# A change to a kernel

A Trainium2 kernel in raw Bass. Each change is traced through the code before it is run; then its result is given, and at the end why.

## The inputs

From the reference program:

~~~python
D_MODEL = 2048
BATCH = 1
SEQ = 256
DEPTH = 1
GRID_W = 64
CTX_LEN = 256
EPS = 1e-6
F32 = jnp.float32
SSD_D_INNER = 2048
SSD_HEADDIM = 64
SSD_HEADS = SSD_D_INNER // SSD_HEADDIM
SSD_GROUPS = 4
SSD_STATE = 128
SSD_CHUNK = 128
SSD_CONV = 5
SSD_GN = SSD_GROUPS * SSD_STATE
SSD_XBC = SSD_D_INNER + 2 * SSD_GN
HY_WIDTH = 2048
HY_ORDER = 2
HY_SHORT = 3
HY_EMB = 33
HY_BANDS = (HY_EMB - 1) // 2
HY_FILTER_HIDDEN = 64
HY_DECAY_TARGET = 1e-2
HY_FAST_DECAY_PCT = 0.3
HY_SLOW_DECAY_PCT = 1.5
N_BRANCH = 2
COL_Z = 0
COL_XBC = COL_Z + SSD_D_INNER
COL_DT = COL_XBC + SSD_XBC
COL_HY = COL_DT + 2 * SSD_HEADS
COL_GATE = COL_HY + (HY_ORDER + 1) * HY_WIDTH
IN_COLS = COL_GATE + N_BRANCH * D_MODEL
MOE_GROUPS = 4
MOE_PER_GROUP = 4
MOE_EXPERTS = MOE_GROUPS * MOE_PER_GROUP
MOE_HIDDEN = 512
MOE_TOPK = 2
kernel_name = 'hybrid_ssd_hyena_hmoe_dit_block'
~~~

The reference program's inputs, by name, type and shape:

~~~text
x: float32 [1, 256, 2048]
c: float32 [1, 2048]
ctx: float32 [1, 256, 2048]
c_ctx: float32 [2048]
ada_w: float32 [1, 2048, 12288]
ada_b: float32 [1, 12288]
norm1_g: float32 [1, 2048]
w_in: float32 [1, 2048, 15424]
ssd_conv_w: float32 [1, 5, 3072]
ssd_conv_b: float32 [1, 3072]
ssd_dt_bias: float32 [1, 2, 32]
ssd_a_log: float32 [1, 2, 32]
ssd_d: float32 [1, 32]
ssd_norm_g: float32 [1, 2048]
w_ssd_out: float32 [1, 2048, 2048]
hy_conv_w: float32 [1, 3, 6144]
hy_conv_b: float32 [1, 6144]
hy_f_w1: float32 [1, 33, 64]
hy_f_b1: float32 [1, 64]
hy_f_freq1: float32 [1, 64]
hy_f_w2: float32 [1, 64, 64]
hy_f_b2: float32 [1, 64]
hy_f_freq2: float32 [1, 64]
hy_f_w3: float32 [1, 64, 8192]
hy_bias: float32 [1, 2, 2048]
w_hy_out: float32 [1, 2048, 2048]
gate_b: float32 [1, 4096]
w_o: float32 [1, 2048, 2048]
norm2_g: float32 [1, 2048]
moe_w_rg: float32 [1, 2048, 4]
moe_b_rg: float32 [1, 4]
moe_w_re: float32 [1, 2048, 16]
moe_b_re: float32 [1, 16]
moe_w_gate: float32 [1, 16, 2048, 512]
moe_w_up: float32 [1, 16, 2048, 512]
moe_w_down: float32 [1, 16, 512, 2048]
final_g: float32 [2048]
~~~

## The kernel

This version passes the check below. Parts that the changes do not touch are left out, as marked.

~~~python
import math
from contextlib import ExitStack
import numpy as np
import concourse.bass as bass
from concourse import mybir
F32 = mybir.dt.float32
F32R = mybir.dt.float32r
ACT = mybir.ActivationFunctionType
ALU = mybir.AluOpType
AX_X = mybir.AxisListType.X
ds = bass.ds
P = 128
D = 2048
L = 256
KT = D // P
# ... lines 16 to 32 left out
SUB = 1024
RAW, HL = 8, 4
# ... lines 35 to 42 left out
VEC_AT, _n = {}, 0
for _name, _rows in VEC_ROWS:
    VEC_AT[_name] = _n
# ... lines 46 to 68 left out
    at = L / 2 - 0.5 - n
# ... lines 70 to 83 left out
        self.sem, self.base, self.i, self.per, self.local = sem, 0, None, 0, 0
# ... lines 85 to 88 left out
    def at(self, back=0):
# ... lines 90 to 94 left out
        self.base, self.local, self.i, self.per = self.base + self.local - start * per, 0, i, per
    def leave(self, end):
        assert self.local == self.per, (self.local, self.per)
        self.base, self.local, self.i = self.base + end * self.per, 0, None
# ... lines 99 to 102 left out
class Stream:
    def __init__(self, k, sem):
        self.k, self.done = k, 0
        self.full = [sem(f"raw_full{s}") for s in range(RAW)]
        self.w_used, self.hi_ready, self.lo_ready = sem("w_used"), sem("hi_ready"), sem("lo_ready")
        self.base = 0
# ... lines 109 to 114 left out
    def load(self, sp, j, src):
        sp.dma_start(self.slot(j, src.shape[1]), src).then_inc(self.full[j % RAW], 16)
    def wait_full(self, eng, i, per, j):
        eng.wait_ge(self.full[j % RAW], i * (16 * per // RAW) + 16 * (self.done // RAW + j // RAW + 1))
    def feed(self, sp, iters, per, src, used, following, start=0):
        base = self.base if used is self.lo_ready else 0
# ... lines 121 to 135 left out
    def split_hi(self, act, i, per, j):
        self.wait_full(act, i, per, j)
        act.wait_ge(self.w_used, i * per + (j + 1 + self.base))
        act.activation(self.k.w_hi[:, j % HL, :], self.k.raw[:, j % RAW, :], ACT.Copy).then_inc(self.hi_ready, 1)
    def split_lo(self, dve, i, per, j):
        dve.wait_ge(self.hi_ready, i * per + (j + 1 + self.base))
        dve.tensor_tensor(self.k.w_lo[:, j % HL, :], self.k.raw[:, j % RAW, :],
                          self.k.w_hi[:, j % HL, :].bitcast(F32), ALU.subtract).then_inc(self.lo_ready, 1)
# ... lines 144 to 147 left out
def build(nc, io, consts):
    ctx = ExitStack()
    with ctx:
        k = Box()
        addr = [(nc.sbuf_base + 63) // 64 * 64]
        end = nc.sbuf_usable_end
        def place(name, shape, dt=F32, at=None):
            size = -(-4 * int(np.prod(shape[1:])) // 32) * 32
            where = addr[0] if at is None else at
            t = nc.alloc_sbuf_tensor_at(name, list(shape), dt, offset=where)
            assert where + size <= end, (name, where + size - end)
            if at is None:
                addr[0] += size
            k.where[name] = (where, where + size)
            return t
        def after(name):
            return k.where[name][1]
        def sem(name):
            return ctx.enter_context(nc.semaphore(name))
        def sems(phase, *names):
            return [sem(f"{phase}_{n}") for n in names]
        k.where = {}
        k.own = Steps(sem("dve_own"))
        k.psum = [ctx.enter_context(nc.psum_tensor(f"bank{b}", [P, 512], F32)) for b in range(8)]
        k.raw = place("raw", [P, RAW, SUB])
        k.w_hi = place("w_hi", [P, HL, SUB], F32R)
        k.w_lo = place("w_lo", [P, HL, SUB], F32R)
        h_both = place("h", [P, 2, 2, KT, L], F32R)
        k.h_hi, k.h_lo = h_both[:, 0], h_both[:, 1]
        for part, name in enumerate(("h_hi", "h_lo")):
            start = k.where["h"][0] + part * 4 * 2 * KT * L
            k.where[name] = (start, start + 4 * 2 * KT * L)
        k.tri = place("tri", [P, 6, P])
        k.ident, k.upper, k.lower, k.below, k.above, k.ones = (k.tri[:, n, :] for n in range(6))
        k.vcol = place("vcol", [P, VEC_SLOTS * P])
        k.modc = place("modc", [P, 2, KT, 2])
# ... lines 184 to 189 stand in the diff
            c = VEC_AT[name] + tile
            return k.vcol[:, c:c + 1] if of is None else k.vcol[of, c:c + 1]
        ada_w = wview(io["ada_w"][0])
        w_in = wview(io["w_in"][0])
        def ada_src(i, j):
            return ada_w[:, j // 2:j // 2 + 1, ds(i * D + (j % 2) * SUB, SUB)]
        def ada_strips(pe, bank, j, w):
# ... lines 197 to 221 left out
        full = place("p1_full", [P, 4, 512], at=k.where["p1_toks"][0])
# ... lines 223 to 263 left out
        with nc.Block() as block:
# ... lines 265 to 417 left out
            def _(act):
                own = Steps(s.act)
                def slab_high(m):
                    n = place1[PROJ, m, 0]
                    act.wait_ge(st.full[n % RAW], 16 * (n // RAW + 1))
                    act.wait_ge(st.w_used, m + 1)
                    act.activation(k.w_hi[:, m % HL, :], k.raw[:, n % RAW, :], ACT.Copy).then_inc(st.hi_ready, 1)
# ... lines 425 to 431 left out
                act.wait_ge(s.cols, 3)
# ... lines 433 to 438 stand in the diff
                        act.wait_ge(s.in_ctx, 16)
# ... lines 440 to 446 left out
                act.activation(wdt_s[:, :, 0:64], wdt[:], ACT.Copy).then_inc(s.cact, 1)
                for kt in range(KT):
                    act.wait_ge(s.tokT, kt + 1)
                    act.activation(xt[:, :, kt, :], k.psum[kt % 4][:].rearrange("p (v n) -> p v n", v=2),
                                   ACT.Copy).then_inc(s.xt, 1)
# ... lines 452 to 465 left out
            def _(dve):
# ... lines 467 to 472 left out
                dve.tensor_copy(k.vcol[:, 0:2 * KT], k.psum[4][:, 0:2 * KT]).then_inc(s.cols, 1)
                def slab_low(m):
                    n = place1[PROJ, m, 0]
                    dve.wait_ge(st.hi_ready, m + 1)
                    dve.tensor_tensor(k.w_lo[:, m % HL, :], k.raw[:, n % RAW, :], k.w_hi[:, m % HL, :].bitcast(F32),
                                      ALU.subtract).then_inc(st.lo_ready, 1)
# ... lines 479 to 570 left out
        gacc = place("p2_gacc", [P, 2, 512], at=k.where["ct"][0])
        grow = place("p2_grow", [P, 512], at=k.where["p2_dtx"][0])
        ada_rows = nc.dram_tensor("ada_rows", (1, 4 * D), F32, kind="Internal").ap()
        k.ada_rows = ada_rows[0]
        BESIDE = 2
# ... lines 576 to 579 left out
        def beside_src(n):
# ... lines 581 to 583 left out
            return ada_w[:, 2 * j:2 * j + 2, 2 * D + 512 * i:2 * D + 512 * (i + 1)]
        def beside_full(eng, i, pos):
            eng.wait_ge(st.full[pos % RAW], i * 32 + 16 * (st.done // RAW - 1 + pos // RAW))
# ... lines 587 to 593 stand in the diff
            @block.sync
            def _(sp):
                sp.dma_start(bc[:, 0:2, :], io["ssd_dt_bias"].rearrange("a b h -> a (b h)")[0]
                             .partition_broadcast(P).rearrange("p (b h) -> p b h", b=2)).then_inc(s.bc, 16)
                sp.dma_start(bc[:, 2:4, :], io["ssd_a_log"].rearrange("a b h -> a (b h)")[0]
                             .partition_broadcast(P).rearrange("p (b h) -> p b h", b=2)).then_inc(s.bc, 16)
                sp.dma_start(bc[:, 4, :], io["ssd_d"][0].partition_broadcast(P)).then_inc(s.bc, 16)
                for n in range(RAW, len(order2) + RAW):
                    kind, i, j = order2[n - RAW]
# ... lines 603 to 609 stand in the diff
                pool.memset(pad[:], 0.0).then_inc(s.zeroed, 1)
                pool.tensor_tensor(halves[:], k.ident[:, 0:64], k.ident[:, 64:P], ALU.add).then_inc(s.zeroed, 1)
# ... lines 612 to 618 stand in the diff
                        pool.wait_ge(s.gbias, 16 * m)
# ... lines 620 to 626 stand in the diff
                start_sum(2)
                store_sum(0)
# ... lines 629 to 631 left out
                pool.wait_ge(k.ada_stored, 64)
            @block.tensor
            def _(pe):
# ... lines 635 to 666 left out
                def project(i, p, both, between):
                    pe.wait_ge(s.padded, i * 4 + 2 * p + 2)
                    n = 512 if both else L
                    for q in range(4):
                        j = 4 * p + q
                        pe.wait_ge(st.lo_ready, i * 8 + j + 1 + st.base)
# ... lines 673 to 679 left out
                        mm.then_inc(st.w_used, 1)
# ... lines 681 to 693 left out
                def second_turn():
                    pe.wait_ge(s.exps, 1)
# ... lines 696 to 704 stand in the diff
                        turn(i - 1, 1)
                    if beside:
                        beside_sum(i - 1)
# ... lines 708 to 720 stand in the diff
                act.sem_inc(s.padded, 4)
                act.sem_inc(s.silud, 2)
                act.wait_ge(s.zeroed, 1)
                def copy_out(i, p, both):
                    act.wait_ge(st.w_used, i * 8 + 4 * p + 4 + HL + st.base)
# ... lines 726 to 754 left out
                def decay_exps():
# ... lines 756 to 758 left out
                    act.activation(ex[:, 4:6, :], ex[:, 4:6, :], ACT.Exp).then_inc(s.exps, 1)
                def split(i, j):
                    beside_full(act, i, 2 * j)
# ... lines 762 to 771 stand in the diff
                    for j in (1, 2):
# ... lines 773 to 783 left out
                act.wait_ge(st.w_used, 8 + HL)
# ... lines 785 to 804 left out
            def _(dve):
# ... lines 806 to 864 left out
                def decay_rest():
# ... lines 866 to 871 left out
                    dve.wait_ge(s.exps, 1)
                    own.own(dve, dve.tensor_tensor(ex[:, 2:6, :], ex[:, 2:6, :], dtr[:], ALU.mult))
                def split(i, j):
                    dve.wait_ge(st.hi_ready, i * 8 + (j + 1 + st.base))
                    dve.tensor_tensor(k.w_lo[:, j % HL, :], k.raw[:, 2 * j % RAW, :],
                                      k.w_hi[:, j % HL, :].bitcast(F32), ALU.subtract).then_inc(st.lo_ready, 1)
                def beside(i, j):
                    m = i - BESIDE
                    pos = 2 * j + 1
                    beside_full(dve, i, pos)
                    if j == 0:
                        dve.wait_ge(s.gbias, 16 * (m + 1))
                    w = st.slot(pos, 2)
# ... lines 885 to 893 stand in the diff
                        beside(i, j)
                    tokens(i - 1, 0)
                    conv(i - 1, 1, True)
                    for j in range(4, 8):
                        split(i, j)
                        beside(i, j)
# ... lines 900 to 938 left out
        arow = place("p3_arow", [P, 512], at=hi0 + 3 * 4 * SUB)
        brow = place("p3_brow", [P, 512], at=after("p3_arow"))
        assert after("p3_brow") <= after("w_hi")
        s = Box()
        (s.ada_used, s.ada_row, s.ada_made, s.staged, s.cb, s.xw, s.states, s.hin, s.yoff, s.spans, s.spans_b,
         s.between, s.dec, s.mix, s.ydiag, s.ydone) = sems(
# ... lines 945 to 951 stand in the diff
                for n in range(RAW, 32 * VECTORS + RAW):
                    sp.wait_ge(s.ada_used, n - RAW + 1)
                    st.load(sp, n, ada_src(3 + n // 32, n % 32) if n < 32 * VECTORS else z_src(0, n - 32 * VECTORS))
            @block.gpsimd
            def _(pool):
# ... lines 957 to 959 left out
                for g in range(VECTORS):
                    pool.dma_start(brow[0:P:32, :], ada_b[:, ds((g + 1) * D, D)].rearrange("a (n c) -> (a n) c", n=4)
                                   ).then_inc(k.ada_stored, 16)
                    pool.wait_ge(k.ada_stored, 64 + g * 32 + 16)
# ... lines 964 to 966 left out
                    pool.dma_start(ada_rows[:, ds((g + 1) * D, D)].rearrange("a (n c) -> (a n) c", n=4), arow[0:P:32, :]
                                   ).then_inc(k.ada_stored, 16)
                    pool.wait_ge(k.ada_stored, 64 + g * 32 + 32)
                    pool.sem_inc(s.ada_made, 1)
            @block.tensor
            def _(pe):
                for g in range(GROUPS):
                    def ada(first, end):
                        for j in range(2 * first, 2 * end):
                            n = PER_PASS * g + j
                            if n % 32 == 0:
# ... lines 978 to 996 stand in the diff
                        pe.wait_ge(s.spans, g * 4 + z + 1)
# ... lines 998 to 1014 left out
                    def carried():
                        pe.wait_ge(s.hin, g + 1)
# ... lines 1017 to 1040 stand in the diff
                def vector_row(v):
                    act.wait_ge(s.ada_used, 32 * v + 32)
                    act.wait_ge(s.ada_made, 2 * v + 2)
                    act.activation(arow[:], k.psum[0][:], ACT.Copy).then_inc(s.ada_row, 1)
                for g in range(GROUPS):
                    act.wait_ge(s.ydone, g + 1)
                    act.activation(bgt[:], k.xbc_act[:, ds(g, 1), 0:L].rearrange("p a n -> p (a n)"), ACT.Copy)
                    act.activation(cgt[:], k.ct[:, ds(g, 1), :].rearrange("p a n -> p (a n)"),
                                   ACT.Copy).then_inc(s.staged, 1)
# ... lines 1050 to 1057 left out
                    def decays(z):
                        act.wait_ge(s.between, g * 4 + z + 1)
                        if z >= 2:
                            act.wait_ge(s.mix, g * 4 + z - 1)
                        act.activation(dec[:, z % 2, :, :].rearrange("p h n -> p (h n)"), k.psum[6 + z % 2][:],
# ... lines 1063 to 1080 stand in the diff
                dve.sem_inc(s.ydone, 1)
                def heads(table, n, col, g):
# ... lines 1083 to 1085 left out
                with dve.Fori(0, GROUPS) as g:
# ... lines 1087 to 1155 left out
                        dve.wait_ge(s.ydiag, g * 4 + 2 * c + 2)
                        own.inc(dve.tensor_tensor(y, y, k.psum[5 - 4 * c][:], ALU.add))
# ... lines 1158 to 1164 stand in the diff
        gz = place("p4_gz", [P, TT, GC], at=low)
# ... lines 1166 to 1168 left out
        k.merged = place("merged", [P, KT, L], at=cl)
        z = Box()
        (z.gate, z.yz, z.sq, z.ms, z.root, z.scaled, z.turned, z.full, z.hi, z.lo, z.sig, z.kept, z.kept0) = sems(
# ... lines 1172 to 1199 left out
        hyo_src = gate_out_src(1, wview(io["w_hy_out"][0]))
# ... lines 1201 to 1227 left out
        with nc.Block() as block:
# ... lines 1229 to 1281 left out
            def _(pe):
# ... lines 1283 to 1338 left out
                def project(b):
# ... lines 1340 to 1343 left out
                    for q in range(4):
                        j = HY0 + 4 * b + q
                        pe.wait_ge(st.lo_ready, j + 1 + st.base)
                        for c in range(2):
                            bank = k.psum[2 * (b % 2) + c]
# ... lines 1349 to 1722 left out
        def wo_src(i, j):
            return row_src(w_o, 0, 512, i, j)
        WO0, MOE0 = 64, 96
# ... lines 1726 to 1748 left out
        lt = place("lt", [P, KT, P], F32R, at=after("mt_hi"))
# ... lines 1750 to 1782 left out
        (s.gated, s.merged, s.in_b, s.in_c, s.in_g, s.hi9, s.lo9, s.read, s.xd) = sems(
            "p7", "gated", "merged", "in_b", "in_c", "in_g", "hi9", "lo9", "read", "xd")
        (s.in_r, s.norm, s.h2, s.turned, s.xt, s.wrs, s.ones_mm, s.raw, s.diag, s.full, s.hi, s.lo,
         s.made, s.ract, s.first, s.picks, s.picked, s.gx, s.lt_hi, s.lt_lo, s.turnp) = sems(
            "p10", "in_r", "norm", "h2", "turned", "xt", "wrs", "ones_mm", "raw", "diag", "full", "hi",
            "lo", "made", "ract", "first", "picks", "picked", "gx", "lt_hi", "lt_lo", "turnp")
        (s.silud, s.hid, s.hidt, s.hidt_hi, s.hidt_lo, s.summed, s.lread, s.spread,
         s.added, s.lhi, s.gfold, s.gs, s.hsm) = sems(
            "p11", "silud", "hid", "hidt", "hidt_hi", "hidt_lo", "summed", "lread",
            "spread", "added", "lhi", "gfold", "gs", "hsm")
        s.ready, s.stored = sems("p12", "ready", "stored")
# ... lines 1794 to 1799 stand in the diff
            return (e % 2, e // 2) if e < BOTH else (e // PER, e % PER)
# ... lines 1801 to 1823 left out
        place_of = {slab: n for n, slab in enumerate(order)}
        def gate_slab(e, q):
            return MOE0 + place_of[GATE, e, q]
        def up_slab(e, q):
# ... lines 1828 to 1834 stand in the diff
            kind, e, q = order[n - MOE0]
            g, m = who(e)
            if kind == DOWN:
                a = w_down[:, ds(base[g] + m, 1)][:, :, 2 * (q % 2):2 * (q % 2) + 2, (q // 2) * 512:(q // 2 + 1) * 512]
            else:
                a = (w_up if kind == UP else w_gate)[:, ds(base[g] + m, 1)][:, :, 2 * q:2 * q + 2, :]
            return a.rearrange("p e k f -> p (e k) f")
# ... lines 1842 to 1850 stand in the diff
                    if n == gate_slab(1, 0):
                        sp.wait_ge(s.first, 2)
# ... lines 1853 to 1859 stand in the diff
                            sp.wait_ge(s.ready, 4 + h + 1)
                        else:
                            sp.wait_ge(s.norm, 19 + h + 1)
                        cols = slice(h * SUB, (h + 1) * SUB)
                        sp.dma_start(io["out"][0, t * P:(t + 1) * P, cols], k.x[:, t, cols]).then_inc(s.stored, 16)
                sp.wait_ge(s.stored, 16 * 4)
            @block.gpsimd
            def _(pool):
                for n, src in enumerate((k.ada_rows[D:2 * D], k.ada_rows[2 * D:3 * D], io["norm2_g"][0])):
                    pool.dma_start(rows8[n * KT:(n + 1) * KT, :], src.rearrange("(r m) -> r m", m=P)).then_inc(s.in_c, 16)
                pool.dma_start(wr[:, :, 0:MG], wview(io["moe_w_rg"][0])).then_inc(s.in_c, 16)
                pool.dma_start(wr[:, :, MG:], wview(io["moe_w_re"][0])).then_inc(s.in_c, 16)
                pool.dma_start(br[:, 0:MG], io["moe_b_rg"][0].partition_broadcast(P)).then_inc(s.in_c, 16)
                pool.dma_start(br[:, MG:], io["moe_b_re"][0].partition_broadcast(P)).then_inc(s.in_c, 16)
                pool.dma_start(slots[:], consts["slots"]).then_inc(s.in_r, 16)
                pool.dma_start(k.above, consts["tri"][:, 4, :]).then_inc(s.in_r, 16)
                for m in range(4):
                    pool.memset(rpri[:, m:m + 1], float(m + 1))
# ... lines 1878 to 1886 stand in the diff
                pool.dma_start(fin[:], io["final_g"][0].partition_broadcast(P)).then_inc(s.in_r, 16)
                pool.wait_ge(s.in_r, 48)
                for n in range(4):
                    cols = slice(n * 512, (n + 1) * 512)
                    pool.wait_ge(s.h2, 2 * n + 2)
                    pool.tensor_tensor(k.macc[:, 1, cols], k.x[:, 1, cols], fin[:, cols], ALU.mult).then_inc(s.made, 1)
            @block.tensor
            def _(pe):
                for n in range(WO0):
# ... lines 1896 to 1898 left out
                    if j == 4 and i:
                        pe.wait_ge(s.merged, i)
                    pe.wait_ge(st.lo_ready, n + 1 + st.base)
# ... lines 1902 to 1909 left out
                    mm.then_inc(st.w_used, 1)
# ... lines 1911 to 1930 left out
                def logits(i):
                    pe.wait_ge(s.xt, i + 1)
                    for c in range(4):
                        kt = 4 * i + c
                        for t in range(TT):
# ... lines 1936 to 1943 stand in the diff
                    pe.wait_ge(s.lo9, j + 1)
                    for kk in range(2):
                        kt = 2 * j + kk
                        for t in range(TT):
                            tok = slice(t * P, (t + 1) * P)
                            mm = mm3(pe, k.psum[4 + 2 * (i % 2) + t][:], (in_hi[:, kt, tok], in_lo[:, kt, tok]),
                                     (st.hi(n, 2)[:, kk, :], st.lo(n, 2)[:, kk, :]), kt == 0, kt == KT - 1)
                    mm.then_inc(st.w_used, 1)
# ... lines 1952 to 1957 stand in the diff
                pe.wait_ge(s.diag, 1)
                pe.wait_ge(s.read, 4)
                for t in range(TT):
                    mm = pe.matmul(k.psum[4][:, t * P:(t + 1) * P], k.ones, diag[:, t, :], start=True, stop=True)
# ... lines 1962 to 1969 left out
                pe.matmul(tot[:, 72:76], k.ones, r[:, 1, 16:20], start=False, stop=True).then_inc(s.raw, 1)
# ... lines 1971 to 2027 left out
                def down(e, j):
                    n, slab = j // 2, down_slab(e, j)
# ... lines 2030 to 2057 left out
                def spread(q, n):
                    pe.wait_ge(s.lread, 4 * q + n + 1)
                    for t in range(TT):
# ... lines 2061 to 2067 left out
                        bank = spread_bank(q, n, t)
# ... lines 2069 to 2115 left out
            def _(act):
                def in_highs(i):
# ... lines 2118 to 2124 stand in the diff
                        if i:
                            act.wait_ge(s.merged, i)
                        for c in range(2):
                            bias = VEC_AT["gate_b"] + KT + 2 * i + c
                            ins = act.activation(g7[:, c, :], k.psum[c][:, 0:L], ACT.Sigmoid,
                                                 bias=k.vcol[:, bias:bias + 1])
# ... lines 2131 to 2140 left out
                def keep_xt(i):
                    act.wait_ge(s.turned, i + 2)
                    for c in range(2):
                        ins = act.activation(xt8[:, 4 * i + 2 * c:4 * i + 2 * c + 2, :].rearrange("p a n -> p (a n)"),
                                             k.psum[c][:], ACT.Copy)
# ... lines 2146 to 2154 stand in the diff
                        keep_xt(i - 1)
                squares_of(3)
# ... lines 2157 to 2161 left out
                def token_highs(kt):
                    act.wait_ge(s.full, kt + 1)
                    act.activation(k.ys_hi[:, kt, :], xs[:, kt % 3, :], ACT.Identity, bias=cc[:, kt:kt + 1]).then_inc(s.hi, 1)
                def picked_highs(kt):
# ... lines 2166 to 2173 left out
                    act.activation(lt[:, kt, 0:SM], gx[:, kt % 2, MID:MID + SM], ACT.Copy).then_inc(s.lt_hi, 1)
# ... lines 2175 to 2177 left out
                def silu(e):
                    act.wait_ge(st.w_used, gate_slab(e, 7) + 1 + HL + st.base)
# ... lines 2180 to 2184 left out
                def silu_folded(e):
# ... lines 2186 to 2188 left out
                    act.activation(gs[:].rearrange("p f n -> p (f n)"), k.psum[1][:, 0:4 * SM], ACT.Silu).then_inc(s.gs, 1)
                def hidden_hi(e):
                    if e:
                        act.wait_ge(st.w_used, down_slab(e - 1, 7) + 1 + HL + st.base)
                    if little(e):
                        act.wait_ge(s.hsm, e // 2 + 1)
                        act.activation(hidt_hi[:, :, 0:SM], gs[:], ACT.Copy).then_inc(s.hidt_hi, 1)
# ... lines 2196 to 2201 left out
                def light_highs(q):
                    if q:
                        act.wait_ge(s.spread, 8 * q)
                    for n in range(4):
                        cols = slice(n * 512, (n + 1) * 512)
                        if q == LIGHT - 1:
                            act.wait_ge(s.ready, n + 1)
                            act.activation(lout_hi[:, cols], lout[:, cols], ACT.Copy).then_inc(s.lhi, 1)
                        elif q:
                            act.wait_ge(st.w_used, down_slab(PER * (q + 2) - 1, 2 * n + 1) + 1 + HL + st.base)
                            act.activation(lout_hi[:, cols], k.psum[4 + n][:], ACT.Copy).then_inc(s.lhi, 1)
                        else:
                            act.wait_ge(s.summed, 4 * BOTH - 3 + n)
                            act.activation(lout_hi[:, cols], lout[:, cols], ACT.Copy).then_inc(s.lhi, 1)
# ... lines 2216 to 2222 stand in the diff
                            token_highs(2 * q + 3)
# ... lines 2224 to 2263 left out
                for h in range(2):
                    cols = slice(h * SUB, (h + 1) * SUB)
                    act.wait_ge(s.made, MADE + 2 * h + 2)
                    act.activation(k.x[:, 1, cols], k.macc[:, 1, cols], ACT.Copy, scale=rstd[:, 1:2]).then_inc(s.norm, 1)
            @block.vector
            def _(dve):
# ... lines 2270 to 2282 left out
                def merge(i):
                    dve.wait_ge(s.gated, i + 1)
                    dve.wait_ge(st.w_used, 8 * i + 8 + HL + st.base)
# ... lines 2286 to 2288 left out
                    m = k.merged[:, 2 * i:2 * i + 2, :]
                    dve.tensor_tensor(m, m, prod7[:], ALU.add).then_inc(s.merged, 1)
                def in_lows(i):
                    dve.wait_ge(s.hi9, i + 1)
# ... lines 2293 to 2300 stand in the diff
                        router_columns()
# ... lines 2302 to 2306 left out
                def residual(i):
                    dve.wait_ge(st.w_used, WO0 + 8 * i + 8 + HL + st.base)
# ... lines 2309 to 2316 left out
                        ins = dve.tensor_tensor(k.x[:, t, cols], k.x[:, t, cols], tmp9[:, t, :], ALU.add)
# ... lines 2318 to 2324 stand in the diff
                        in_lows(7)
# ... lines 2326 to 2339 left out
                dve.wait_ge(s.raw, 4)
                dve.wait_ge(s.made, 2)
# ... lines 2342 to 2414 left out
                def token_lows(kt):
                    dve.wait_ge(s.hi, kt + 1)
                    dve.scalar_tensor_tensor(out=k.ys_lo[:, kt, :], in0=xs[:, kt % 3, :], scalar=cc[:, kt:kt + 1],
                                             in1=k.ys_hi[:, kt, :].bitcast(F32), op0=ALU.add,
                                             op1=ALU.subtract).then_inc(s.lo, 1)
                def picked_lows(kt):
                    dve.wait_ge(s.lt_hi, kt + 1)
                    dve.tensor_tensor(mt_lo[:, kt, :], gx[:, kt % 2, 0:MID], mt_hi[:, kt, :].bitcast(F32), ALU.subtract)
                    dve.tensor_tensor(lt[:, kt, SM:P], gx[:, kt % 2, MID:MID + SM], lt[:, kt, 0:SM].bitcast(F32),
                                      ALU.subtract).then_inc(s.lt_lo, 1)
# ... lines 2425 to 2445 left out
                def expert_weights():
# ... lines 2447 to 2455 left out
                    dve.sem_inc(s.picks, 1)
# ... lines 2457 to 2462 stand in the diff
                    dve.sem_inc(s.picks, 1)
                def hidden(e):
                    dve.wait_ge(st.w_used, up_slab(e, 7) + 1 + HL + st.base)
# ... lines 2466 to 2481 left out
                def hidden_lo(e):
                    dve.wait_ge(s.hidt_hi, e + 1)
                    if little(e):
                        dve.tensor_tensor(hidt_hi[:, :, SM:P], gs[:], hidt_hi[:, :, 0:SM].bitcast(F32),
                                          ALU.subtract).then_inc(s.hidt_lo, 1)
# ... lines 2487 to 2492 left out
                def add_up(e, n):
                    dve.wait_ge(st.w_used, down_slab(e, 2 * n + 1) + 1 + HL + st.base)
# ... lines 2495 to 2502 left out
                    else:
                        for t in range(TT):
                            bank = k.psum[4 + 2 * (n % 2) + t]
# ... lines 2506 to 2510 left out
                def read_light(q):
                    for n in range(4):
                        cols = slice(n * 512, (n + 1) * 512)
                        dve.wait_ge(s.lhi, 4 * q + n + 1)
                        dve.tensor_tensor(lout_lo[:, cols], k.psum[4 + n][:] if q else lout[:, cols],
                                          lout_hi[:, cols].bitcast(F32), ALU.subtract).then_inc(s.lread, 1)
# ... lines 2517 to 2534 left out
                token_scaled(0)
# ... lines 2536 to 2542 stand in the diff
                        if q < 7:
# ... lines 2544 to 2644 left out
def kernel(**inputs):
# ... lines 2646 to 2648 left out
    arrays, io, consts = {}, {}, {}
    for name, value in inputs.items():
# ... lines 2651 to 2654 left out
        io[name] = nc.dram_tensor("in_" + name, a.shape, F32, kind="ExternalInput").ap()
    for name, a in shape_constants().items():
        arrays["table_" + name] = a
        consts[name] = nc.dram_tensor("table_" + name, a.shape, F32, kind="ExternalInput").ap()
    io["out"] = nc.dram_tensor("out", (1, L, D), F32, kind="ExternalOutput").ap()
# ... lines 2660 to 2662 left out
~~~

## The check

Each version is built for the chip and then run in the instruction-level simulator with its race detector on. The run must end, and the outputs must be finite and agree with the reference within bounds. A version can fail by a data race, a semaphore race, a deadlock, NaN or inf, wrong values, a read of memory that it has not written, or a refusal by the build. The simulator fills memory that was never written with NaN and refuses most reads of bytes that still belong to an earlier tile. The race detector takes semaphore waits and drains, with what follows from them, as order. Queue order serves between TensorE's matmuls and transposes, except in the row-tile case below; on another engine it does not order a compute instruction's write after an earlier compute instruction's read, whatever the distance. It also counts as data races, when nothing orders them, two engines on one PSUM bank and 32-partition quadrant, reads included; two matmuls from different row tiles of one tiling mode into one bank and quadrant; and two Pool instructions in which different Q7 cores both read or both write the same 16 partitions, the cores being counted from each operand's start partition. A wait on an engine's compute instruction covers its earlier compute instructions. Most reads of SBUF or PSUM bytes last written under another tensor's name are refused, padding included.

## Change 1, to the kernel above

~~~diff
--- before.py
+++ after.py
@@ -184,6 +184,7 @@
         k.cpad = place("cpad", [P, KT, 32])
         k.small = place("small", [P, 64])
         k.hmid = place("hmid", [P, L])
+        g2c = place("g2c", [P, KT], at=(end - 64) // 32 * 32)
         free = addr[0]
         st = Stream(k, sem)
         def vec(name, tile, of=None):
@@ -433,6 +434,7 @@
                 act.activation(k.cpad[:, :, 0:2].rearrange("p kt v -> p v kt"),
                                k.vcol[:, VEC_AT["c"]:VEC_AT["c"] + 2 * KT].rearrange("p (v kt) -> p v kt", v=2),
                                ACT.Silu).then_inc(s.cact, 1)
+                act.activation(g2c[:], k.vcol[:, VEC_AT["c"]:VEC_AT["c"] + KT], ACT.Silu)
                 act.wait_ge(s.in_tok, 16)
                 for t in range(4):
                     if t == 2:
@@ -587,7 +589,7 @@
         s = Box()
         (s.padded, s.conved, s.silud, s.turned, s.tok_copied, s.zeroed,
          s.bc, s.dt_sb, s.dt_tok, s.soft, s.act, s.dts, s.sums, s.rest,
-         s.exps, s.gbias, s.gadd, s.gsum, s.grow, k.ada_stored) = sems(
+         s.exps, s.gbias, k.gadd, k.gsum, k.grow, k.ada_stored) = sems(
             "p2", "padded", "conved", "silud", "turned", "tok_copied", "zeroed", "bc",
             "dt_sb", "dt_tok", "soft", "act", "dts", "sums", "rest", "exps", "gbias", "gadd", "gsum", "grow", "ada_stored")
         with nc.Block() as block:
@@ -603,7 +605,7 @@
                     if kind == "x":
                         sp.wait_ge(st.lo_ready, st.base + 8 * i + j + 1)
                     else:
-                        sp.wait_ge(s.gadd, 16 * i + 2 * j + 2)
+                        sp.wait_ge(k.gadd, 16 * i + 2 * j + 2)
                     st.load(sp, n, beside_src(n) if n < len(order2) else ada_src(3, n - len(order2)))
             @block.gpsimd
             def _(pool):
@@ -612,7 +614,7 @@
                 pool.wait_ge(s.rest, 1)
                 def start_sum(m):
                     if m >= 2:
-                        pool.wait_ge(s.gsum, m - 1)
+                        pool.wait_ge(k.gsum, m - 1)
                     pool.memset(gacc[:, m % 2, :], 0.0).then_inc(s.zeroed, 1)
                     pool.wait_ge(s.zeroed, m + 3)
                     if m:
@@ -620,7 +622,7 @@
                     pool.dma_start(gacc[0:1, m % 2, :], io["ada_b"][0:1, 2 * D + 512 * m:2 * D + 512 * (m + 1)]
                                    ).then_inc(s.gbias, 16)
                 def store_sum(m):
-                    pool.wait_ge(s.grow, m + 1)
+                    pool.wait_ge(k.grow, m + 1)
                     pool.dma_start(ada_rows[:, 512 * m:512 * (m + 1)], grow[0:1, :]).then_inc(k.ada_stored, 16)
                 start_sum(0)
                 start_sum(1)
@@ -696,9 +698,9 @@
                     turn(0, 1)
                 def beside_sum(i):
                     pe.wait_ge(s.tok_copied, min(i * 4 + 6, 24))
-                    pe.wait_ge(s.gadd, i * 16 - 16 * BESIDE + 16)
+                    pe.wait_ge(k.gadd, i * 16 - 16 * BESIDE + 16)
                     pe.matmul(k.psum[4][0:32, :], k.ones[:, 0:32], gacc[:, (i - BESIDE) % 2, :], start=True,
-                              stop=True).then_inc(s.gsum, 1)
+                              stop=True).then_inc(k.gsum, 1)
                 def body(i, first=False, last=False, beside=False):
                     project(i, 0, not last, {0: step_tokens, 2: first_turn, 3: decay_sums} if first else {})
                     if not first:
@@ -708,13 +710,13 @@
                     project(i, 1, not last, {1: second_turn} if first else {})
                     if not last:
                         if beside:
-                            pe.wait_ge(s.grow, i - BESIDE)
+                            pe.wait_ge(k.grow, i - BESIDE)
                         turn(i, 0)
                 body(1, first=True)
                 for i in range(2, 5):
                     body(i, beside=i > BESIDE)
                 body(5, last=True, beside=True)
-                pe.wait_ge(s.grow, 3)
+                pe.wait_ge(k.grow, 3)
                 beside_sum(5)
             @block.scalar
             def _(act):
@@ -762,10 +764,10 @@
                     act.wait_ge(st.w_used, i * 8 + (j + 1 + st.base))
                     act.activation(k.w_hi[:, j % HL, :], k.raw[:, 2 * j % RAW, :], ACT.Copy).then_inc(st.hi_ready, 1)
                 def row(i):
-                    act.wait_ge(s.gsum, i - BESIDE + 1)
+                    act.wait_ge(k.gsum, i - BESIDE + 1)
                     if i > BESIDE:
                         act.wait_ge(k.ada_stored, 16 * (i - BESIDE))
-                    act.activation(grow[0:32, :], k.psum[4][0:32, :], ACT.Copy).then_inc(s.grow, 1)
+                    act.activation(grow[0:32, :], k.psum[4][0:32, :], ACT.Copy).then_inc(k.grow, 1)
                 def body(i, last=False, beside=False):
                     split(i, 0)
                     silu(i - 1, 0, True)
@@ -885,9 +887,9 @@
                     for kk in range(2):
                         kt = 2 * j + kk
                         if kt:
-                            dve.wait_ge(s.gadd, 16 * m + kt)
+                            dve.wait_ge(k.gadd, 16 * m + kt)
                         dve.scalar_tensor_tensor(out=gacc[:, m % 2, :], in0=w[:, kk, :], scalar=k.cpad[:, kt, 0:1],
-                                                 in1=gacc[:, m % 2, :], op0=ALU.mult, op1=ALU.add).then_inc(s.gadd, 1)
+                                                 in1=gacc[:, m % 2, :], op0=ALU.mult, op1=ALU.add).then_inc(k.gadd, 1)
                 def body(i, last=False):
                     for j in range(4):
                         split(i, j)
@@ -945,7 +947,7 @@
             "p3", "ada_used", "ada_row", "ada_made", "staged", "cb", "xw", "states", "hin", "yoff", "spans",
             "spans_b", "between", "dec", "mix", "ydiag", "ydone")
         ada_b = io["ada_b"][0:1, 2 * D:]
-        VECTORS, PER_PASS = 3, 24
+        VECTORS, PER_PASS = 2, 16
         with nc.Block() as block:
             @block.sync
             def _(sp):
@@ -978,19 +980,20 @@
                                 pe.wait_ge(s.ada_row, n // 32 + 1)
                             st.wait_full(pe, g, PER_PASS, j)
                             ada_strips(pe, k.psum[0], n % 32, st.slot(j, 1)).then_inc(s.ada_used, 1)
-                    ada(0, 2)
+                    ada(0, 1)
                     pe.wait_ge(s.staged, g * 2 + 2)
                     for c in range(TT):
                         mm = pe.matmul(k.psum[5][:, c * P:(c + 1) * P], bgt[:, c * P:(c + 1) * P],
                                        cgt[:, c * P:(c + 1) * P], start=True, stop=True)
                     mm.then_inc(s.cb, 1)
-                    ada(2, 3)
+                    ada(1, 2)
                     pe.wait_ge(s.xw, g + 1)
                     for d in range(2):
                         for t in range(TT):
                             pe.matmul(k.psum[1 + d][:], bg[:, TT + t, :], xw[:, 2 * d + t, :],
                                       start=(t == 0), stop=(t == TT - 1))
-                        ada(3 + d, 4 + d)
+                        if d == 0:
+                            ada(2, 3)
                     pe.matmul(k.psum[3][:], bg[:, 0, :], xw[:, 4, :], start=True, stop=True)
                     pe.matmul(k.psum[4][:], bg[:, 1, :], xw[:, 5, :], start=True, stop=True).then_inc(s.states, 1)
                     def between(z):
@@ -1017,24 +1020,21 @@
                         for bank, c, state in ((1, 0, h0[:, 0, :]), (2, 0, hin[:, 1, :]), (3, 1, hin[:, 0, :]),
                                                (4, 1, h0[:, 1, :])):
                             mm = pe.matmul(k.psum[bank][:], cgt[:, c * P:(c + 1) * P], state, start=True, stop=True)
-                            if bank == 2:
-                                ada(7, 8)
                         mm.then_inc(s.yoff, 1)
                     between(0)
-                    ada(5, 6)
+                    ada(3, 4)
                     between(1)
-                    ada(6, 7)
+                    ada(4, 5)
                     carried()
                     within(0)
-                    ada(8, 9)
+                    ada(5, 6)
                     between(2)
+                    ada(6, 7)
                     within(1)
-                    ada(9, 10)
+                    ada(7, 8)
                     between(3)
                     within(2)
-                    ada(10, 11)
                     within(3)
-                    ada(11, 12)
             @block.scalar
             def _(act):
                 act.sem_inc(s.ada_row, 1)
@@ -1063,18 +1063,14 @@
                                        ACT.Exp).then_inc(s.dec, 1)
                     spans_b(0)
                     spans_b(1)
-                    if g == 1:
-                        vector_row(0)
                     decays(0)
                     spans_b(2)
                     decays(1)
-                    if g == 2:
-                        vector_row(1)
                     spans_b(3)
                     decays(2)
+                    if g % 2:
+                        vector_row(g // 2)
                     decays(3)
-                    if g == 3:
-                        vector_row(2)
             @block.vector
             def _(dve):
                 own = k.own
@@ -1158,7 +1154,7 @@
                     dve.wait_ge(own.sem, own.at())
                     dve.sem_inc(s.ydone, 1)
                     own.leave(GROUPS)
-        st.done += 96
+        st.done += 64
         k.ys_hi = place("ys_hi", [P, KT, L], F32R, at=free)
         k.ys_lo = place("ys_lo", [P, KT, L], F32R, at=after("ys_hi"))
         low = after("ys_lo")
@@ -1794,6 +1790,30 @@
         w_gate = io["moe_w_gate"][0].rearrange("e (kt p) f -> p e kt f", p=P)
         w_up = io["moe_w_up"][0].rearrange("e (kt p) f -> p e kt f", p=P)
         w_down = io["moe_w_down"][0].rearrange("e (ft p) n -> p e ft n", p=P)
+        g2acc = place("p7_g2acc", [P, D], at=k.where["lt"][0])
+        g2row = place("p7_g2row", [P, 512], at=after("p7_g2acc"))
+        BESIDE0, BESIDE1 = 9, 73
+        STORED = 64 + 32 * VECTORS
+        ring7 = []
+        for n in range(MOE0):
+            ring7.append((n, None))
+            if n % 2 and BESIDE0 <= n < BESIDE1:
+                ring7.append((None, (n - BESIDE0) // 2))
+        place7 = {slab: at for at, slab in enumerate(ring7)}
+        SHIFT = 32
+        def ring_at(n):
+            return place7[n, None] if n < MOE0 else n + SHIFT
+        def ring_full(eng, at):
+            eng.wait_ge(st.full[at % RAW], 16 * (st.done // RAW + at // RAW + 1))
+        def split_hi(act, n):
+            at = ring_at(n)
+            ring_full(act, at)
+            act.wait_ge(st.w_used, n + 1 + st.base)
+            act.activation(k.w_hi[:, n % HL, :], k.raw[:, at % RAW, :], ACT.Copy).then_inc(st.hi_ready, 1)
+        def split_lo(dve, n):
+            dve.wait_ge(st.hi_ready, n + 1 + st.base)
+            dve.tensor_tensor(k.w_lo[:, n % HL, :], k.raw[:, ring_at(n) % RAW, :],
+                              k.w_hi[:, n % HL, :].bitcast(F32), ALU.subtract).then_inc(st.lo_ready, 1)
         PICKED = (2, 0, 1)
         BOTH = 2 * PER
         def who(e):
@@ -1828,7 +1848,7 @@
             return MOE0 + place_of[UP, e, q]
         def down_slab(e, j):
             return MOE0 + place_of[DOWN, e, j]
-        MADE = 2
+        MADE = 3
         def spread_bank(q, n, t):
             return 1 + 2 * t - (n % 2 if q == LIGHT - 1 else 0)
         def expert_src(n, base):
@@ -1842,9 +1862,19 @@
         with nc.Block() as block:
             @block.sync
             def _(sp):
-                for n in range(RAW, MOE0):
-                    sp.wait_ge(st.lo_ready, n - RAW + 1 + st.base)
-                    st.load(sp, n, hyo_src(n // 8, n % 8) if n < WO0 else wo_src((n - WO0) // 8, n % 8))
+                def released(at):
+                    n, m = ring7[at]
+                    if m is None:
+                        sp.wait_ge(st.lo_ready, n + 1 + st.base)
+                    else:
+                        sp.wait_ge(k.gadd, 64 + m + 1)
+                for at in range(RAW, len(ring7)):
+                    released(at - RAW)
+                    n, m = ring7[at]
+                    if m is not None:
+                        st.load(sp, at, ada_src(5, m))
+                    else:
+                        st.load(sp, at, hyo_src(n // 8, n % 8) if n < WO0 else wo_src((n - WO0) // 8, n % 8))
                 sp.wait_ge(s.first, 1)
                 base = [sp.value_load(first[0:1, 0:1], min_val=0, max_val=EXPERTS - PER)]
                 for n in range(MOE0, MOE0 + 24 * EXPERTS):
@@ -1853,7 +1883,7 @@
                         base += [sp.value_load(first[0:1, q:q + 1], min_val=0, max_val=EXPERTS - PER)
                                  for q in range(1, MG)]
                     sp.wait_ge(st.lo_ready, n - RAW + 1 + st.base)
-                    st.load(sp, n, expert_src(n, base))
+                    st.load(sp, n + SHIFT, expert_src(n, base))
                 for h in range(2):
                     for t in range(TT):
                         if t == 0:
@@ -1878,9 +1908,16 @@
                     ins = pool.memset(pri[:, m:m + 1], float(4 - m))
                 ins.then_inc(s.made, 1)
                 pool.tensor_tensor(halves8[:], k.ident[:, 0:SM], k.ident[:, SM:P], ALU.add).then_inc(s.made, 1)
+                pool.memset(g2acc[:], 0.0).then_inc(s.made, 1)
+                pool.wait_ge(s.made, 3)
+                pool.dma_start(g2acc[0:1, :], io["ada_b"][0:1, 5 * D:6 * D]).then_inc(k.ada_stored, 16)
                 pool.wait_ge(st.w_used, WO0 - 4 + HL + st.base)
                 pool.dma_start(gt1[:], k.ada_rows[0:D].partition_broadcast(P)).then_inc(s.in_b, 16)
                 pool.dma_start(k.x[:], io["x"][0].rearrange("(t p) d -> p t d", p=P)).then_inc(s.in_b, 16)
+                pool.wait_ge(k.grow, 5)
+                pool.dma_start(k.ada_rows[3 * D:4 * D].rearrange("(n c) -> n c", n=4), g2row[0:P:32, :]
+                               ).then_inc(k.ada_stored, 16)
+                pool.wait_ge(k.ada_stored, STORED + 32)
                 pool.wait_ge(st.w_used, MOE0 + HL + st.base)
                 pool.dma_start(gt2[:], k.ada_rows[3 * D:4 * D].partition_broadcast(P)).then_inc(s.in_g, 16)
                 pool.wait_ge(s.summed, 4 * BOTH)
@@ -1936,8 +1973,17 @@
                             mm = pe.matmul(k.psum[2 + t][:, 0:MG + EXPERTS], xt8[:, kt, t * P:(t + 1) * P], wrs[:, kt, :],
                                            start=(kt == 0), stop=(kt == KT - 1))
                     mm.then_inc(s.raw, 1)
+                def gate_row():
+                    pe.wait_ge(s.merged, 8)
+                    pe.wait_ge(k.gadd, 64 + 32)
+                    for n in range(4):
+                        mm = pe.matmul(k.psum[3][32 * n:32 * n + 32, :], k.ones[:, 0:32],
+                                       g2acc[:, n * 512:(n + 1) * 512], start=True, stop=True)
+                    mm.then_inc(k.gsum, 1)
                 for n in range(WO0, MOE0):
                     i, j = (n - WO0) // 8, n % 8
+                    if n == BESIDE1:
+                        gate_row()
                     if j == 0 and i >= 2:
                         pe.wait_ge(s.read, i - 1)
                     pe.wait_ge(st.lo_ready, n + 1 + st.base)
@@ -1952,6 +1998,8 @@
                     if i and j == 3:
                         turn_x(i - 1)
                     if i and j == 5:
+                        if i == 1:
+                            pe.wait_ge(k.grow, 5)
                         logits(i - 1)
                 turn_x(3)
                 logits(3)
@@ -2118,7 +2166,7 @@
                     act.wait_ge(s.merged, i + 1)
                     act.activation(in_hi[:, 2 * i:2 * i + 2, :], k.merged[:, 2 * i:2 * i + 2, :], ACT.Copy).then_inc(s.hi9, 1)
                 for n in range(WO0):
-                    st.split_hi(act, 0, 0, n)
+                    split_hi(act, n)
                     i, j = n // 8, n % 8
                     if j == 7:
                         act.wait_ge(st.w_used, 8 * i + 4 + HL + st.base)
@@ -2146,9 +2194,12 @@
                     ins.then_inc(s.xt, 1)
                 for n in range(WO0, MOE0):
                     i, j = (n - WO0) // 8, n % 8
-                    st.split_hi(act, 0, 0, n)
+                    split_hi(act, n)
                     if i == 0 and j == 3:
                         in_highs(7)
+                    if n == BESIDE1 + 2:
+                        act.wait_ge(k.gsum, 5)
+                        act.activation(g2row[:], k.psum[3][:], ACT.Copy).then_inc(k.grow, 1)
                     if i and j == 5:
                         squares_of(i - 1)
                     if i and j == 7:
@@ -2216,7 +2267,7 @@
                 token_highs(0)
                 token_highs(1)
                 for n, (kind, e, q) in enumerate(order, MOE0):
-                    st.split_hi(act, 0, 0, n)
+                    split_hi(act, n)
                     if kind == GATE and e == 0:
                         if q < 7:
                             token_highs(2 * q + 2)
@@ -2293,8 +2344,23 @@
                     tiles = slice(2 * i, 2 * i + 2)
                     dve.tensor_tensor(in_lo[:, tiles, :], k.merged[:, tiles, :], in_hi[:, tiles, :].bitcast(F32),
                                       ALU.subtract).then_inc(s.lo9, 1)
+                def beside(n):
+                    if not (n % 2 and BESIDE0 <= n < BESIDE1):
+                        return
+                    m = (n - BESIDE0) // 2
+                    at = place7[None, m]
+                    ring_full(dve, at)
+                    if m == 0:
+                        dve.wait_ge(k.ada_stored, STORED + 16)
+                    if m >= 2:
+                        dve.wait_ge(k.gadd, 64 + m - 1)
+                    cols = slice((m % 2) * SUB, (m % 2 + 1) * SUB)
+                    dve.scalar_tensor_tensor(out=g2acc[:, cols], in0=k.raw[:, at % RAW, :],
+                                             scalar=g2c[:, m // 2:m // 2 + 1], in1=g2acc[:, cols], op0=ALU.mult,
+                                             op1=ALU.add).then_inc(k.gadd, 1)
                 for n in range(WO0):
-                    st.split_lo(dve, 0, 0, n)
+                    split_lo(dve, n)
+                    beside(n)
                     if n % 8 == 3 and n > 8:
                         merge(n // 8 - 1)
                     if n == 14:
@@ -2318,7 +2384,8 @@
                     ins.then_inc(s.xd, 1)
                 for n in range(WO0, MOE0):
                     i, j = (n - WO0) // 8, n % 8
-                    st.split_lo(dve, 0, 0, n)
+                    split_lo(dve, n)
+                    beside(n)
                     if i == 0 and j == 2:
                         merge(7)
                     if i == 0 and j == 4:
@@ -2457,6 +2524,7 @@
                     do(dve.tensor_tensor(hcomb, o1, wide(heavy, PER), ALU.mult))
                 def way_back():
                     dve.wait_ge(s.turnp, 1)
+                    dve.wait_ge(k.ada_stored, STORED + 32)
                     dve.tensor_copy(back[:, 0:2, :], k.psum[4][:].rearrange("p (q n) -> p q n", q=2))
                     dve.tensor_copy(back[:, 2, :], k.psum[5][:, 0:L])
                     do(dve.tensor_copy(lcomb[:], k.psum[5][:, 256:256 + LIGHT * PER].rearrange("p (q n) -> p q n", q=LIGHT)))
@@ -2536,7 +2604,7 @@
                 token(0)
                 token(1)
                 for n, (kind, e, q) in enumerate(order, MOE0):
-                    st.split_lo(dve, 0, 0, n)
+                    split_lo(dve, n)
                     if e >= EXPERTS - 2 and kind != DOWN and q % 2:
                         gated_sum(8 * (e - EXPERTS + 2) + (4 if kind == UP else 0) + q // 2)
                     if kind == GATE and e == 0:
~~~

### Trace

1. Hunks in order.
- Adds `g2c` (64 bytes, top of SBUF), filled by ACT in phase 1.
- Moves `gadd`, `gsum`, `grow` from `s` to `k`, with their phase 2 uses renamed.
- Phase 3: `VECTORS, PER_PASS = 2, 16`, new `ada` spans, and `vector_row` moved and made `g // 2`; `st.done += 64`.
- Phase 7: `g2acc`, `g2row` over `lt`, a 128-position `ring7`, `SHIFT = 32`, `MADE = 3`.
- SP loads the ring. Pool clears `g2acc`, loads its bias, stores row 3. PE gets `gate_row` into bank 3. ACT copies it. DVE gets `beside`, and `way_back` gets a wait.

2. `g2c`. `(end - 64) // 32 * 32` plus 64 stays within `end`. Its source is `VEC_AT["c"]` to `+ KT`, the v=0 half, as `cpad[:, kt, 0:1]` is. `act.wait_ge(s.cols, 3)` precedes. Does a late overlay reach the top 64 bytes? The top addresses of the phases are left out; no printed line shows one.

3. Counters carried over. Phase 2 runs `beside` for i=2..5, so m=0..3, 16 increments each: `gadd` ends at 64. `beside_sum` runs for i=2..5: `gsum` ends at 4 and `grow` at 4. `store_sum` gives `ada_stored` 64, matching `pool.wait_ge(k.ada_stored, 64)`.

4. Phase 3 coverage. Spans are (0,1),(1,2),(2,3) at d=0,(3,4),(4,5),(5,6),(6,7),(7,8): j=0..15 once each. g=0..3 gives n=0..63, two vectors of 32. `st.wait_full(pe, g, 16, j)` needs g*32 + 16*(done/8 + j/8 + 1), two loads per slot per pass. The loads use `ada_src(3 + n // 32, ...)`, i.e. parts 3 and 4, and the tail of eight is `z_src`. Total 64, so `st.done += 64` agrees and stays a multiple of 8.

5. Does the moved `vector_row` deadlock? At g=1 ACT waits `ada_used` 32 after `decays(2)` and before `decays(3)`. The 32nd slab is in `ada(7, 8)`, after `within(1)` and before `between(3)`. `decays(2)` needs `between` g*4+3, issued earlier, and `mix` g*4+1, from z=0. `within(1)` concerns z=1, whose `decays(1)` precedes on ACT. Then PE goes on. At g=2, n=32 waits `ada_row` 2, given by `vector_row(0)` in g=1. The cycle does not close. `vector_row(1)` waits `ada_used` 64, reached at g=3. `ada_made` 2v+2 depends partly on lines left out, but its formula is per vector and no longer-lived vector exists.

6. Bank 0 in phase 3: vector 1's first strip follows ACT's read through `ada_row`. Moving the strips off the `yoff` loop removes no wait except those inside `ada`.

7. `ada_stored`: 64 + 2*32 = 128 = `STORED`. Rows 1 and 2 are stored there, row 0 in phase 2, row 3 now in phase 7.

8. Ring. Slabs 0..8 at 0..8, slab 9 at 9, m=0 at 10, slab 10 at 11, slab 11 at 12, m=1 at 13. The last odd n below 73 is 71: m=31, slab 71 at 102, m=31 at 103, slab 72 at 104, slab 95 at 127. Length is 128, and slab 96 lands at 96+32=128. The eight preloads are slabs 0..7, still at positions 0..7. SP's first load is position 8 after `released(0)`; position 18 waits on m=0's `gadd` 65. For slab 96, `lo_ready` for slab 88 covers position 120, same slot 0. Expert loads use `n + SHIFT`, and readers use `ring_at(n)`.

9. Can SP stall behind a beside slab? Position 18 waits for DVE at n=9, which needs positions 9 and 10, loaded already. At the end, position 111 waits on m=31 at 103, whose own load waited on position 95. Each release refers to a position eight back, consumed in DVE order. No cycle.

10. `beside` data. `ada_src(5, m)` takes kt=m//2 and half m%2; scalar `g2c[:, m // 2]`, columns `(m % 2) * SUB`. For m=2, the wait is `gadd` 65, which is m=0's completion on the same columns; m=31 waits 94, completion of m=29. The output, both tensors and the scalar are fp32 in SBUF starting at partition 0; one starting quadrant for the SBUF inputs is what the Trainium skill (VectorE: DVE Perf Modes) asks for.

11. `g2acc` initialisation. Pool's memset is the third `made` increment; Pool waits 3, then DMAs row 0 and gives `ada_stored` 144. DVE waits `STORED + 16` at m=0. The second DMA comes only after `grow` 5, so 144 cannot be met by another increment. `MADE = 3` shifts ACT's final `made` waits to match; DVE's `made` 2 still covers the earlier two.

12. `gate_row` at PE n=73 waits `merged` 8 and `gadd` 96. DVE gives merge(7) at n=66 and m=31 at n=71. DVE n=71 needs ACT's high of 71, which needs slab 67 consumed; PE has consumed 72. `in_highs(7)` at n=67 follows merge(7). No cycle. ACT at n=75 needs slab 71 consumed, then `gsum` 5; PE has given it before 73.

13. Bank 3 conflicts. `logits` writes `psum[2 + t]`, so bank 3 for t=1. The first call is at n=77, after `pe.wait_ge(k.grow, 5)`, so ACT's read is finished. Earlier bank 3 use belongs to the merge work, covered by `merged` 8 as far as printed; in_hi products use banks 4 to 7, turned tokens 0 and 1. The four outputs fill partitions 0..127, so ACT's full copy reads no unwritten row. They are column tiles with full K, not different row tiles.

14. Overlay. `lt` is 16*128*4 = 8192 bytes, exactly `g2acc`. ACT writes `lt` later, after it waited `gsum` 5, so PE's reads are done. `g2row` lies after; its DMA read is finished by `ada_stored` 160, and `way_back` waits for that. What shares those bytes between phase start and n=75 is in lines 1726 to 1782, left out; it stays unresolved.

15. Row 3. `g2row[0:P:32, :]` has four rows of 512, matching the destination. Pool waits 160 before reading row 3 into `gt2`. The Trainium skill (DMA: Bandwidth & Descriptors) requires exactly such a completion wait. Bias is `5 * D`, the same part as the weights. `gt1` and `x` are issued before the `grow` wait, so residual work needed by PE does not hang on it.

16. Weighing: no printed line yields a failure. The riskiest access is bank 3 between `gate_row` and `logits`, closed by `pe.wait_ge(k.grow, 5)`; the remaining doubt is the unseen placement under `g2acc`, `g2row` and `g2c`. The forecast is a pass.

Verdict before the run: it passes the check (chance of passing: 76 in 100).

### Result

The version passed the check. It also gave the right result on a Trainium2 chip.

## Why change 1 passed

A near version failed with a data race:

~~~text
RaceCondition: Single-core race (core 0)
WRITE(back_11654) without proper synchronization with prior op READ(p7_g2row_11676) that updates p2_ada_stored to 160, but this WRITE only waited on p2_ada_stored >= 144. The prior op is SDMA packets on SWDGE queue 0 (qPoolDynamic) engines 0,1,2,3 (#70 on engine 0).
Prior Instruction I-13682 :  PL DMACopy wait:S[p2_grow]>=5 out=[dt.float32@ada_rows_set+6144:[[512, 4], [1, 512]]] in=[dt.float32@p7_g2row_11676_set:[[16384, 4], [1, 512]]] queue=qPoolDynamic mode=Copy oob_is_err=True cce_op=AluOpType.bypass single_packet=False ant_dge_precooked=False  update:S[p2_ada_stored]+=16
[cut]
~~~

From that version to this one:

~~~diff
--- before.py
+++ after.py
@@ -2525,4 +2525,5 @@
                 def way_back():
                     dve.wait_ge(s.turnp, 1)
+                    dve.wait_ge(k.ada_stored, STORED + 32)
                     dve.tensor_copy(back[:, 0:2, :], k.psum[4][:].rearrange("p (q n) -> p q n", q=2))
                     dve.tensor_copy(back[:, 2, :], k.psum[5][:, 0:L])
~~~

The fragile place is the buffer `g2row`, of which the store reads four rows. Pool's DMA reads `g2row[0:P:32, :]` into row 3 of `ada_rows`, and its bytes are later reused.

In the near version, the message names a WRITE to `back` against that READ of `p7_g2row`. The write had only waited for `p2_ada_stored >= 144`, while the DMA's completion brings it to 160. Two phase 7 DMAs raise the semaphore from `STORED` = 64 + 32 * 2 = 128. The bias load into `g2acc[0:1, :]` gives 144, and the row store gives 160. The vector engine's only printed wait on `k.ada_stored` before `way_back` is `STORED + 16` in `beside`, which covers the load only.

`dve.wait_ge(k.ada_stored, STORED + 32)` now stands before the three copies into `back` and `lcomb`, so the source has been read before it is overwritten. Pool's own wait for 160 orders Pool's reading of row 3. The message shows that it did not order the vector engine's write. The placement of `back` is left out; the message supplies the overlap.

The rule is the Trainium skill's, on DMA bandwidth and descriptors: only the full completion increment says that a DMA is done. The detector takes a wait on it as order.

The trace in hindsight. The forecast was right. Step 14 decided it: it counted the read of `g2row` as finished at 160 and cited the wait in `way_back`, the very line whose absence caused the near version's race. It did not name `back` as the tile that reuses the bytes, and step 16 ranked bank 3 as riskier. That order was a judgement; no run removed `pe.wait_ge(k.grow, 5)`. Step 1 is wrong in one detail: it puts `g2row` over `lt`, but `g2acc` fills exactly the bytes of `lt` and `g2row` starts after them, as step 14 says. Steps 2, 5, 13 and 14 rested partly on left-out lines: the top of SBUF, the `ada_made` waits, earlier bank 3 use and the bytes under `g2acc` before the copy. The passing check found no fault in any of them, and the chip run gave the right result.

To carry over. When a change lays a temporary buffer over bytes that a later tile reuses, find each DMA that reads the buffer and check that the engine writing the later tile is ordered after that DMA's full completion count. A wait on another engine, or on an earlier count of the same semaphore, need not give that order.
